# A change to a kernel

A Trainium2 kernel in Tile for eight cores. Each change is traced through the code before it is run; then its result is given, and at the end why.

## The reference

~~~python
import jax, jax.numpy as jnp
from jax import lax
import numpy as np
D_MODEL = 1024
BATCH = 1
SEQ = 1024
DEPTH = 1
CHUNK = 64
D_RNN = 1280
N_LRU_BLOCKS = 16
LRU_BLOCK = D_RNN // N_LRU_BLOCKS
CONV_WIDTH = 4
LRU_C = 8.0
N_HEADS = 16
N_KV_HEADS = 4
HEAD_DIM = 64
Q_GROUP = N_HEADS // N_KV_HEADS
WINDOW = 128
WINDOW_CHUNKS = WINDOW // CHUNK
D_ATTN = N_HEADS * HEAD_DIM
D_KV = N_KV_HEADS * HEAD_DIM
D_FF = ((-(-8 * D_MODEL // 3)) + 255) // 256 * 256
RMS_EPS = 1e-6
IN_SPLITS = [D_RNN, D_RNN, D_ATTN, D_KV, D_KV, D_MODEL, D_MODEL]
D_IN = sum(IN_SPLITS)
kernel_name = "hybrid_rglru_swa_sink_alibi_sandwich"
def rms_norm(x, g):
    xf = x.astype(jnp.float32)
    y = xf * lax.rsqrt(jnp.mean(xf * xf, axis=-1, keepdims=True) + RMS_EPS)
    return (y * g.astype(jnp.float32)).astype(x.dtype)
def _lru_combine(left, right):
    a_l, b_l = left
    a_r, b_r = right
    return a_l * a_r, a_r * b_l + b_r
def rg_lru_branch(u, conv_w, conv_b, w_rg, b_rg, w_ig, b_ig, lru_lambda):
    B, S, _ = u.shape
    u = lax.conv_general_dilated(
        u, conv_w[:, None, :].astype(u.dtype), window_strides=(1,),
        padding=[(CONV_WIDTH - 1, 0)], dimension_numbers=("NWC", "WIO", "NWC"),
        feature_group_count=D_RNN) + conv_b
    ub = u.reshape(B, S, N_LRU_BLOCKS, LRU_BLOCK)
    r = jax.nn.sigmoid(jnp.einsum("bsnc,ncd->bsnd", ub, w_rg).reshape(B, S, D_RNN) + b_rg)
    i = jax.nn.sigmoid(jnp.einsum("bsnc,ncd->bsnd", ub, w_ig).reshape(B, S, D_RNN) + b_ig)
    log_a = -LRU_C * r.astype(jnp.float32) * jax.nn.softplus(-lru_lambda.astype(jnp.float32))
    a = jnp.exp(log_a)
    b = jnp.sqrt(-jnp.expm1(2.0 * log_a)) * (i * u).astype(jnp.float32)
    _, h = lax.associative_scan(_lru_combine, (a, b), axis=1)
    return h.astype(u.dtype)
def _shift_chunks(t, s):
    if s == 0:
        return t
    pad = [(0, 0), (s, 0)] + [(0, 0)] * (t.ndim - 2)
    return jnp.pad(t, pad)[:, : t.shape[1]]
def sliding_window_sink_attention(q, k, v, attn_sinks):
    B, S, _ = q.shape
    NC = S // CHUNK
    KB = WINDOW_CHUNKS * CHUNK
    q = q.reshape(B, NC, CHUNK, N_KV_HEADS, Q_GROUP, HEAD_DIM)
    k = k.reshape(B, NC, CHUNK, N_KV_HEADS, HEAD_DIM)
    v = v.reshape(B, NC, CHUNK, N_KV_HEADS, HEAD_DIM)
    kb = jnp.concatenate([_shift_chunks(k, s) for s in reversed(range(WINDOW_CHUNKS))], axis=2)
    vb = jnp.concatenate([_shift_chunks(v, s) for s in reversed(range(WINDOW_CHUNKS))], axis=2)
    scale = HEAD_DIM ** -0.5
    scores = jnp.einsum("bcqkgd,bcskd->bckgqs", q, kb).astype(jnp.float32) * scale
    slopes = jnp.exp2(-8.0 * (jnp.arange(N_HEADS, dtype=jnp.float32) + 1.0) / N_HEADS)
    qi = jnp.arange(CHUNK)[:, None]
    kj = jnp.arange(KB)[None, :]
    dist = jnp.abs(qi + (WINDOW_CHUNKS - 1) * CHUNK - kj).astype(jnp.float32)
    alibi = (-slopes[:, None, None] * dist).reshape(N_KV_HEADS, Q_GROUP, CHUNK, KB)
    scores = scores + alibi
    src_chunk = jnp.arange(NC)[:, None] - (WINDOW_CHUNKS - 1) + kj // CHUNK
    valid = src_chunk >= 0
    scores = jnp.where(valid[None, :, None, None, None, :], scores, -jnp.inf)
    sink = jnp.broadcast_to(attn_sinks.astype(jnp.float32).reshape(1, 1, N_KV_HEADS, Q_GROUP, 1, 1),
                            scores.shape[:-1] + (1,))
    probs = jax.nn.softmax(jnp.concatenate([scores, sink], axis=-1), axis=-1)[..., :-1]
    out = jnp.einsum("bckgqs,bcskd->bcqkgd", probs.astype(v.dtype), vb)
    return out.reshape(B, S, D_ATTN)
def setup_float32(seed: int = 0) -> dict:
    key = jax.random.key(0)
    ks = jax.random.split(key, 24)
    f32 = jnp.float32
    L = DEPTH
    def nrm(k, shape, fan_in):
        return jax.random.normal(k, shape, f32) * (fan_in ** -0.5)
    def gain(k, shape):
        return 1.0 + 0.05 * jax.random.normal(k, shape, f32)
    u = jax.random.uniform(ks[9], (L, D_RNN), f32, 0.9, 0.999)
    a0 = u ** (1.0 / LRU_C)
    lru_lambda = jnp.log(a0) - jnp.log1p(-a0)
    return {
        "x": jax.random.normal(ks[0], (BATCH, SEQ, D_MODEL), f32),
        "norm_pre_mix": gain(ks[1], (L, D_MODEL)),
        "w_in": nrm(ks[2], (L, D_MODEL, D_IN), D_MODEL),
        "conv_w": nrm(ks[3], (L, CONV_WIDTH, D_RNN), CONV_WIDTH),
        "conv_b": 0.02 * jax.random.normal(ks[4], (L, D_RNN), f32),
        "w_rg": nrm(ks[5], (L, N_LRU_BLOCKS, LRU_BLOCK, LRU_BLOCK), LRU_BLOCK),
        "b_rg": 0.02 * jax.random.normal(ks[6], (L, D_RNN), f32),
        "w_ig": nrm(ks[7], (L, N_LRU_BLOCKS, LRU_BLOCK, LRU_BLOCK), LRU_BLOCK),
        "b_ig": 0.02 * jax.random.normal(ks[8], (L, D_RNN), f32),
        "lru_lambda": lru_lambda,
        "attn_sinks": 0.5 * jax.random.normal(ks[10], (L, N_HEADS), f32),
        "w_lru_br": nrm(ks[11], (L, D_RNN, D_MODEL), D_RNN),
        "w_attn_br": nrm(ks[12], (L, D_ATTN, D_MODEL), D_ATTN),
        "b_gate": 0.02 * jax.random.normal(ks[13], (L, 2 * D_MODEL), f32),
        "w_out": nrm(ks[14], (L, D_MODEL, D_MODEL), D_MODEL),
        "norm_post_mix": gain(ks[15], (L, D_MODEL)),
        "norm_pre_ffn": gain(ks[16], (L, D_MODEL)),
        "w_ffn_gate": nrm(ks[17], (L, D_MODEL, D_FF), D_MODEL),
        "w_ffn_up": nrm(ks[18], (L, D_MODEL, D_FF), D_MODEL),
        "w_ffn_down": nrm(ks[19], (L, D_FF, D_MODEL), D_FF),
        "norm_post_ffn": gain(ks[20], (L, D_MODEL)),
    }
def reference_float32(x, norm_pre_mix, w_in, conv_w, conv_b, w_rg, b_rg, w_ig, b_ig, lru_lambda,
              attn_sinks, w_lru_br, w_attn_br, b_gate, w_out, norm_post_mix,
              norm_pre_ffn, w_ffn_gate, w_ffn_up, w_ffn_down, norm_post_ffn):
    bounds = [0] + [int(c) for c in np.cumsum(IN_SPLITS)]
    for l in range(DEPTH):
        h = rms_norm(x, norm_pre_mix[l])
        proj = h @ w_in[l]
        lru_u, lru_y, q, k, v, g_lru_pre, g_attn_pre = [
            proj[..., bounds[j]:bounds[j + 1]] for j in range(len(IN_SPLITS))]
        g_lru = jax.nn.sigmoid(g_lru_pre + b_gate[l, :D_MODEL])
        g_attn = jax.nn.sigmoid(g_attn_pre + b_gate[l, D_MODEL:])
        lru_h = rg_lru_branch(lru_u, conv_w[l], conv_b[l], w_rg[l], b_rg[l],
                              w_ig[l], b_ig[l], lru_lambda[l])
        lru_out = lru_h * jax.nn.gelu(lru_y)
        attn_out = sliding_window_sink_attention(q, k, v, attn_sinks[l])
        merged = g_lru * (lru_out @ w_lru_br[l]) + g_attn * (attn_out @ w_attn_br[l])
        mix = merged @ w_out[l]
        x = x + rms_norm(mix, norm_post_mix[l])
        h = rms_norm(x, norm_pre_ffn[l])
        f = (jax.nn.silu(h @ w_ffn_gate[l]) * (h @ w_ffn_up[l])) @ w_ffn_down[l]
        x = x + rms_norm(f, norm_post_ffn[l])
    return x
_drawn_inputs = setup_float32
def setup_float32(seed=0):
    import zlib
    import numpy as np
    out = dict(_drawn_inputs(seed))
    spreads = {}
    factors = {'b_rg': 8.0, 'b_ig': 8.0, 'b_gate': 8.0}
    for name, (base, spread) in spreads.items():
        noise = np.random.default_rng([zlib.crc32(name.encode()), seed]).standard_normal(out[name].shape)
        drawn = base * np.exp(spread * noise) if base else spread * noise
        out[name] = __import__('jax').numpy.asarray(drawn.astype(out[name].dtype))
    for name, factor in factors.items():
        out[name] = (out[name] * factor).astype(out[name].dtype)
    return out
def setup_inputs():
    return {k: jnp.asarray(v).astype(jnp.bfloat16) for k, v in setup_float32(0).items()}
def reference(**inputs):
    out = reference_float32(**{k: v.astype(jnp.float32) for k, v in inputs.items()})
    return jax.tree.map(lambda v: v.astype(jnp.bfloat16), out)
~~~

## The kernel

This version passes the check below. Parts that the changes do not touch are left out, as marked.

~~~python
import numpy as np
import ml_dtypes
from concourse import mybir, bass
from concourse.libnrt import PhysicalAddress, logical_to_physical_core_id
from concourse.replica_groups import get_dma_mask_from_physical
F32 = mybir.dt.float32
BF = mybir.dt.bfloat16
ACT = mybir.ActivationFunctionType
ALU = mybir.AluOpType
AX = mybir.AxisListType
ALL = [list(range(8))]
CORES = ("core_a", "core_b", "hbm")
EPS = 1e-6
ENG = mybir.EngineType
def input_shard_spec():
    return {
        "x": (None, CORES, None),
        "conv_w": (None, None, CORES),
        "conv_b": (None, CORES),
        "b_rg": (None, CORES),
        "b_ig": (None, CORES),
        "lru_lambda": (None, CORES),
        "w_rg": (None, CORES, None, None),
        "w_ig": (None, CORES, None, None),
        "attn_sinks": (None, CORES),
    }
def kernel(tc, ins, outs):
    with tc.manual_schedule(engines={ENG.PE, ENG.Activation, ENG.DVE, ENG.SP, ENG.Pool}):
        body(tc, ins, outs)
def body(tc, ins, outs):
# ... lines 31 to 50 left out
    def sdma(dst, src, depth=4):
        i = nc.sync.dma_start(out=dst, in_=src)
        if len(stream) >= depth:
            tc.add_manual_dep(i.ins, stream[-depth].ins.name,
                              mybir.DependencyInfo(mybir.DependencyClass.Sync, mybir.DependencyReason.DATA), reason="pace")
        stream.append(i)
        return i
# ... lines 58 to 63 left out
    ):
        turn = {"big": 0, "sml": 0}
        def psbig(name):
            turn["big"] += 1
            return pp.tile([128, 1024], F32, name=name, offset=(turn["big"] - 1) % 3 * 4096)
        def psat(name, slot):
            return pp.tile([128, 1024], F32, name=name, offset=slot * 4096)
        def bank(name, b, shape=(128, 512), dt=F32):
            return pp.tile(list(shape), dt, name=name, offset=b * 2048)
        def psml(name, shape=(128, 512), dt=F32):
            turn["sml"] += 1
            return bank(name, 6 + turn["sml"] % 2, shape, dt)
        wph = tc.sbuf_pool(name="ph1", bufs=1)
        p1 = wph.__enter__()
        def t1_(name, shape, dt, **kw):
            return p1.tile(list(shape), dt, name=name, **kw)
        win = {}
        WN = {"u0": 128, "mix": 128, "q": 128, "y0": 128, "v": 64, "g0": 128, "g1": 128}
        for nm in ("u0", "mix", "q", "y0"):
            win[nm] = t1_("win_" + nm, (128, 8, WN[nm]), BF)
        hown = [t1_("hown%d" % a, (128, 2, 128), BF) for a in range(4)]
        acc0 = t1_("acc0", (128, 1024), F32, tag="acc", bufs=2)
        wgt = t1_("wgt", (128, 6, 128), BF)
        qT = t1_("qT", (64, 8, 2, 2, 64), BF)
        kT = t1_("kT", (64, 1024), BF)
        uc0, uc1 = t1_("uc0", (128, 1024), BF), t1_("uc1", (128, 1024), BF)
        tr0 = t1_("tr0", (128, 1024), F32)
        tri1 = t1_("tri1", (64, 1024), F32)
        gzt = t1_("gzt", (128, 2, 1024), BF, tag="sb", bufs=2)
        gz = [gzt[:, j, :] for j in range(2)]
        sb_0 = t1_("sb0", (128, 8, 128), F32, tag="sb", bufs=2)
        V1, V2 = t1_("V1", (128, 8, 64), BF), t1_("V2", (128, 9, 64), BF)
        ti0 = t1_("ti0", (128, 1024), BF)
        bb1 = t1_("bb1", (64, 1024), BF)
        a0 = t1_("a0", (128, 1024), F32)
        a1 = t1_("a1", (64, 1024), F32)
        y0, y1 = t1_("y0", (128, 1024), BF), t1_("y1", (64, 1024), BF)
        xo = cp.tile([128, 1024], BF, name="xo")
        nc.sync.dma_start(out=xo[:], in_=ins["x"][0, :, :])
        ident = cp.tile([128, 128], BF, name="ident")
        nc.scalar.dma_start(out=ident[:], in_=t_id[:, :])
        grow = cp.tile([8, 2, 128], BF, name="grow")
        nc.gpsimd.dma_start(out=grow[:, 0, :], in_=ins["norm_pre_mix"][0, :].rearrange("(k p) -> k p", p=128))
        nc.gpsimd.dma_start(out=grow[:, 1, :], in_=ins["norm_pre_ffn"][0, :].rearrange("(k p) -> k p", p=128))
        ones = cp.tile([128, 128], BF, name="ones")
        nc.gpsimd.memset(ones[:], 1.0)
        eps = cp.tile([128, 1], F32, name="eps")
        nc.vector.memset(eps[:], EPS)
        warm = cp.tile([128, 512], BF, name="warm")
        nc.vector.memset(warm[:], 0.0)
        for j in range(2):
            nc.vector.memset(gz[j], 0.0)
        nc.vector.memset(wgt[:], 0.0)
        nc.vector.memset(uc1[:], 0.0)
        dum = cp.tile([128, 1], F32, name="dum")
        def preload(func):
            nc.scalar.activation(dum[:], eps[:], func)
        preload(ACT.Sqrt)
        pid = nc.sync.partition_id()
        kvh = pid // 2
        for nm in ("v", "g0", "g1"):
            win[nm] = t1_("win_" + nm, (128, 8, WN[nm]), BF)
        def wld(nm, lo, n, start, eng=None):
            return (eng or nc.sync).dma_start(out=win[nm][:, :, lo:lo + n],
                                       in_=w_in[0, :, bass.ds(start, n)].rearrange("(k p) n -> p k n", p=128))
        wld("u0", 0, 128, pid * 160)
        wld("mix", 0, 32, pid * 160 + 1280 + 128)
        wld("mix", 32, 32, pid * 160 + 128)
        wld("mix", 64, 64, kvh * 64 + 3584)
        parf = cp.tile([128, 2, 8], F32, name="parf")
        nc.gpsimd.memset(parf[:], 0.0)
        prow = cp.tile([8, 160], BF, name="prow")
        nc.gpsimd.dma_start(out=prow[0:4, :], in_=ins["conv_w"][0, :, :])
        for j, nm in enumerate(["conv_b", "b_rg", "b_ig", "lru_lambda"]):
            nc.gpsimd.dma_start(out=prow[4 + j:5 + j, :], in_=ins[nm][0:1, :])
        sink = cp.tile([128, 1], BF, name="sink")
        def wgt_load(eng, g):
            w = ins[("w_rg", "w_ig")[g]]
            eng.dma_start(out=wgt[0:80, 2 * g, 0:80], in_=w[0, 0, :, :])
            eng.dma_start(out=wgt[80:128, 2 * g, 80:128], in_=w[0, 1, 0:48, 0:48])
            eng.dma_start(out=wgt[32:64, 2 * g + 1, 80:128], in_=w[0, 1, 48:80, 0:48])
            eng.dma_start(out=wgt[80:128, 4, 32 * g:32 * g + 32], in_=w[0, 1, 0:48, 48:80])
            eng.dma_start(out=wgt[32:64, 5, 32 * g:32 * g + 32], in_=w[0, 1, 48:80, 48:80])
        for j, nm in enumerate(("norm_post_mix", "norm_post_ffn")):
            nc.gpsimd.dma_start(out=gzt[0:1, j, :], in_=ins[nm][0:1, :])
        brow = cp.tile([2, 128], BF, name="brow")
        for j in range(2):
            nc.sync.dma_start(out=brow[j:j + 1, :], in_=ins["b_gate"][0:1, bass.ds(pid * 128 + j * 1024, 128)])
        nslope = cp.tile([128, 1], F32, name="nslope")
        nc.sync.dma_start(out=nslope[:], in_=t_slope[bass.ds(pid, 1), :].rearrange("a p -> p a"))
        erep = cp.tile([128, 128], BF, name="erep")
        nc.sync.dma_start(out=erep[:], in_=t_rep[bass.ds(pid, 1), :, :].rearrange("a p c -> (a p) c"))
        for h in range(2):
            nc.sync.dma_start(out=sink[h * 64:(h + 1) * 64, :], in_=ins["attn_sinks"][0:1, h:h + 1].broadcast_to([64, 1]))
        dst = cp.tile([128, 2, 128], F32, name="dst")
        def rstd_of(ssq, name, bias=None, pool=cp):
            sd = pool.tile([128, 1], F32, name=name + "_sd")
            nc.scalar.activation(sd[:], ssq, ACT.Sqrt, scale=1.0 / 1024.0, bias=(bias if bias is not None else eps[:, 0:1]))
            r = pool.tile([128, 1], F32, name=name + "_r")
            nc.vector.reciprocal(r[:], sd[:])
            return r
        junk = cp.tile([128, 1024], BF, name="junk")
        ssq = cp.tile([128, 2], F32, name="ssq")
        bsq = cp.tile([128, 1], F32, name="bsq")
        nc.vector.scalar_tensor_tensor(junk[:, 512:], xo[:, 512:], 1.0, xo[:, 512:], ALU.mult, ALU.mult, accum_out=ssq[:, 0:1])
        nc.scalar.activation(junk[:, 0:512], xo[:, 0:512], ACT.Square, accum_out=ssq[:, 1:2])
        nc.vector.tensor_scalar(bsq[:], ssq[:, 0:1], 1.0 / 1024.0, EPS, ALU.mult, ALU.add)
        rs = rstd_of(ssq[:, 1:2], "n1", bias=bsq[:, 0:1])
        nc.scalar.dma_start(out=dst[:], in_=t_dist[:, :, :])
# ... lines 173 to 179 left out
        gcol = cp.tile([128, 2, 8], BF, name="gcol")
        nc.vector.tensor_copy(gcol[:], gps[:])
        gmix, gpre = gcol[:, 0, :], gcol[:, 1, :]
        gcf = cp.tile([128, 8], F32, name="gcf")
        nc.gpsimd.tensor_copy(gcf[:], gpre)
        NQ = 4
        KQ = 8 // NQ
# ... lines 187 to 192 left out
        for a in range(NQ):
# ... lines 194 to 196 left out
            if a in (1, 3):
                nc.tensor.matmul(wup[:], lhsT=warm[:, 0:128], rhs=warm[:], start=True, stop=True)
            hlast = nc.vector.tensor_tensor(hown[a][:], pt[:], gmix[:, a * KQ:(a + 1) * KQ].unsqueeze(2).broadcast_to([128, KQ, 128]), ALU.mult)
            hT.append(p1.tile([128, 8, KQ, 128], BF, name="hT%d" % a))
        with tc.collective(replica_groups=ALL, shared_outs=[h[:] for h in hT], sems=NQ) as cc:
# ... lines 202 to 204 left out
            for a in range(NQ):
                cc.wait_inc(s[a], n[a], acquire=[hT[a][:]])
        prp = psml("prp", (128, 2, 8), BF)
        nc.tensor.transpose(prp[:, 0, :], prow[:, 0:128], ident[0:8, 0:8])
        nc.tensor.transpose(prp[0:64, 1, :], prow[:, 96:160], ident[0:8, 0:8])
        nc.vector.tensor_copy(parf[:, 0, :], prp[:, 0, :])
        nc.vector.tensor_copy(parf[32:64, 1, :], prp[32:64, 1, :])
        bgp = psml("bgp", (128, 2), BF)
        nc.tensor.transpose(bgp[:], brow[:], ident[0:2, 0:2])
        bgf = cp.tile([128, 2], F32, name="bgf")
        nc.vector.tensor_copy(bgf[:], bgp[:])
        sc = cp.tile([128, 2, 8], F32, name="sc")
        c2 = cp.tile([128, 2, 4], F32, name="c2")
        lo = cp.tile([64, 4], F32, name="lo")
        lam = parf[:, :, 7]
        nc.vector.tensor_scalar(sc[:, :, 0], lam, -1.0, None, ALU.mult)
        nc.vector.tensor_tensor(sc[:, :, 1], sc[:, :, 0], lam, ALU.max)
        nc.scalar.activation(sc[:, :, 2], sc[:, :, 1], ACT.Exp, scale=-1.0)
        nc.scalar.activation(sc[:, :, 3], sc[:, :, 2], ACT.Ln, bias=1.0)
        nc.vector.tensor_scalar(sc[:, :, 4], sc[:, :, 0], 0.0, None, ALU.max)
        nc.vector.tensor_tensor(sc[:, :, 5], sc[:, :, 4], sc[:, :, 3], ALU.add)
        nc.vector.tensor_scalar(c2[:, :, 0], sc[:, :, 5], 2.0, None, ALU.mult)
        nc.vector.tensor_scalar(c2[:, :, 1], sc[:, :, 5], -4.0, None, ALU.mult)
        nc.vector.tensor_scalar(c2[:, :, 2:4], parf[:, :, 5:7], 0.5, None, ALU.mult)
        nc.vector.tensor_copy(lo[0:32, 0:3], c2[32:64, 1, 0:3])
        nc.vector.tensor_copy(lo[32:64, 2:3], c2[32:64, 1, 3:4])
        sinkf = cp.tile([128, 1], F32, name="sinkf")
        nc.gpsimd.tensor_copy(sinkf[:], sink[:])
        bias = cp.tile([128, 2, 128], F32, name="bias")
        bias0 = cp.tile([128, 2, 128], F32, name="bias0")
        for b in (bias, bias0):
            nc.gpsimd.tensor_scalar(b[:], dst[:], nslope[:, 0:1], 1.0, ALU.mult, ALU.mult)
        nc.gpsimd.memset(bias0[:, 0, 64:128], -1e30)
        ls1 = p1.tile([128, 1024], BF, name="ls1")
        nc.gpsimd.memset(ls1[:], 0.0)
        nc.gpsimd.memset(V2[:, 0:1, :], 0.0)
        nc.gpsimd.memset(V2[:, 8:9, :], 0.0)
        qd = wld("q", 0, 128, pid * 128 + 2560)
        tc.add_manual_dep(qd.ins, hlast.ins.name, mybir.DependencyInfo(mybir.DependencyClass.Sync, mybir.DependencyReason.DATA), reason="behind the gather")
        wld("v", 0, 64, kvh * 64 + 3840)
        wld("y0", 0, 128, pid * 160 + 1280)
        wld("g0", 0, 128, pid * 128 + 4096)
        wld("g1", 0, 128, pid * 128 + 5120)
        wgt_load(nc.sync, 0)
        watt = wpd.tile([128, 8, 1024], BF, name="watt", offset=0)
        wl0 = wpd.tile([128, 8, 1024], BF, name="wl0", offset=16384)
        wl1 = wpd.tile([128, 2, 1024], BF, name="wl1", offset=32768)
        wout = wpo.tile([128, 8, 1024], BF, name="wout", offset=0)
# ... lines 253 to 262 left out
        NPRE = 6
        def gu_load(j, pool):
            i, which = j // 2, j % 2
            t = pool.tile([128, 8, 256], BF, name="gu%d" % j)
            src = ins[("w_ffn_gate", "w_ffn_up")[which]][0, :, i * 256:(i + 1) * 256].rearrange("(k p) n -> p k n", p=128)
            for h in range(2):
                sdma(t[:, 4 * h:4 * h + 4, :], src[:, 4 * h:4 * h + 4, :])
            gu[j] = t
        for j in range(NPRE):
            gu_load(j, wpf)
        def hrhs(k, lo_, hi_):
            return hT[k // KQ][:, lo_:hi_, k % KQ, :]
        def proj_q(ps, nm, a):
            for hf in range(2):
                for k in range(a * KQ, (a + 1) * KQ):
                    nc.tensor.matmul(ps[:, hf * 512:(hf + 1) * 512], lhsT=win[nm][:, k, :],
                                     rhs=hrhs(k, hf * 4, (hf + 1) * 4), start=(k == 0), stop=(k == 7))
        def proj(name, nm):
            ps = psbig(name)
            for hf in range(2):
                for k in range(8):
                    nc.tensor.matmul(ps[:, hf * 512:(hf + 1) * 512], lhsT=win[nm][:, k, :],
                                     rhs=hrhs(k, hf * 4, (hf + 1) * 4), start=(k == 0), stop=(k == 7))
            return ps
        psu, psm, psq = psbig("psu"), psbig("psm"), psbig("psq")
        gposts = []
        for j in range(2):
            gp = pp.tile([128, 1024], F32, name="gp%d" % j, offset=(8192, 12288)[j])
            for hf in range(2):
                nc.tensor.matmul(gp[:, hf * 512:(hf + 1) * 512], lhsT=ones[:], rhs=gz[j][:, hf * 512:(hf + 1) * 512], start=True, stop=True)
            g = cp.tile([128, 1024], BF, name="gpost%d" % j)
# ... lines 294 to 299 left out
        for a in range(NQ):
            proj_q(psq, "q", a)
        preload(ACT.Gelu_apprx_tanh)
        def conv_act(ps, r, t, acc):
            nc.scalar.activation(acc[r, :], ps[r, :], ACT.Identity, scale=parf[r, t, 3:4], bias=parf[r, t, 4:5])
        def conv_dve(ps, r, t, u, acc):
            cw = lambda k: parf[r, t, k:k + 1]
            for s in (1, 2):
                nc.vector.scalar_tensor_tensor(acc[r, s:], ps[r, 0:1024 - s], cw(3 - s), acc[r, s:], ALU.mult, ALU.add)
            nc.vector.scalar_tensor_tensor(u[r, 3:], ps[r, 0:1021], cw(0), acc[r, 3:], ALU.mult, ALU.add)
            nc.vector.tensor_copy(u[r, 0:3], acc[r, 0:3])
        R0, R1, L = slice(0, 128), slice(32, 64), slice(0, 32)
        acc1 = p1.tile([128, 1024], F32, name="acc1", tag="acc", bufs=2)
        conv_act(psu, R0, 0, acc0)
        nc.scalar.activation(kT[:], psm[64:128, :], ACT.Copy)
        nc.scalar.activation(y1[32:64, :], psm[0:32, :], ACT.Gelu_apprx_tanh)
        conv_act(psm, R1, 1, acc1)
        conv_dve(psu, R0, 0, uc0, acc0)
        conv_dve(psm, R1, 1, uc1, acc1)
        for h in range(2):
            nc.scalar.activation(qT[:, :, :, h, :], psq[h * 64:(h + 1) * 64, :].rearrange("p (j c q) -> p j c q", j=8, c=2), ACT.Copy, scale=0.125)
        preload(ACT.Exp)
        psv = psml("psv")
        for t in range(8):
            for k in range(8):
                nc.tensor.matmul(psv[:, t * 64:(t + 1) * 64], lhsT=hT[k // KQ][:, t, k % KQ, :], rhs=win["v"][:, k, :], start=(k == 0), stop=(k == 7))
        nc.scalar.activation(V1[:], psv[:].rearrange("p (t d) -> p t d", t=8), ACT.Copy)
        nc.gpsimd.tensor_copy(V2[0:64, 0:8, :], V1[0:64])
        nc.gpsimd.tensor_copy(V2[64:128, 1:9, :], V1[64:128])
        def proj_hf(ps, nm, hf, ks=range(8)):
            for k in ks:
                nc.tensor.matmul(ps[:, hf * 512:(hf + 1) * 512], lhsT=win[nm][:, k, :],
                                 rhs=hrhs(k, hf * 4, (hf + 1) * 4), start=(k == 0), stop=(k == 7))
        asend = p1.tile([128, 8, 128], BF, name="asend")
        gsend = p1.tile([128, 2, 8, 128], BF, name="gsend")
        sbs, nms = [], []
        def scores(bt):
            pss = psbig("pss%d" % bt)
            for ci in range(8):
                c = bt * 8 + ci
                lq = qT[:, c // 2, c % 2, :, :]
                if c % 2:
                    nc.tensor.matmul(pss[:, ci * 128:(ci + 1) * 128], lhsT=lq, rhs=kT[:, (c - 1) * 64:(c + 1) * 64], start=True, stop=True)
                else:
                    pc = max(c - 1, 0)
                    nc.tensor.matmul(pss[:, ci * 128:ci * 128 + 64], lhsT=lq, rhs=kT[:, c * 64:(c + 1) * 64], start=True, stop=True)
                    nc.tensor.matmul(pss[:, ci * 128 + 64:(ci + 1) * 128], lhsT=lq, rhs=kT[:, pc * 64:(pc + 1) * 64], start=True, stop=True)
            sb = sb_0 if bt == 0 else t1_("sb1", (128, 8, 128), F32, tag="sb", bufs=2)
            p4 = pss[:].rearrange("p (j c k) -> p j c k", j=4, c=2)
            s4 = sb[:].rearrange("p (j c) k -> p j c k", c=2)
            lo_ = 0
            if bt == 0:
                nc.vector.tensor_tensor(s4[:, 0, :, :], p4[:, 0, :, :], bias0[:], ALU.add)
                lo_ = 1
            nc.vector.tensor_tensor(s4[:, lo_:, :, :], p4[:, lo_:, :, :], bias[:].unsqueeze(1).broadcast_to([128, 4 - lo_, 2, 128]), ALU.add)
            mx = p1.tile([128, 8], F32, name="mx%d" % bt)
            nc.vector.tensor_reduce(mx[:], sb[:], axis=AX.X, op=ALU.max)
            nm = p1.tile([128, 8], F32, name="nm%d" % bt)
            nc.vector.tensor_scalar(nm[:], mx[:], sinkf[:, 0:1], -1.0, ALU.max, ALU.mult)
            nc.gpsimd.tensor_tensor(sb[:], sb[:], nm[:].unsqueeze(2).broadcast_to([128, 8, 128]), ALU.add)
            sbs.append(sb)
            nms.append(nm)
        psy = psat("psy", 2)
        scores(0)
        proj_hf(psy, "y0", 0, range(0, 4))
        scores(1)
        def gate_mm(name, ps, w0, w1):
            for hf in range(2):
                cs = slice(hf * 512, (hf + 1) * 512)
                nc.tensor.matmul(ps[:, cs], lhsT=wgt[:, w0, :], rhs=uc0[:, cs], start=True, stop=False)
                nc.tensor.matmul(ps[:, cs], lhsT=wgt[:, w1, :], rhs=uc1[:, cs], start=False, stop=True)
        th1 = p1.tile([128, 1024], F32, name="th1", tag="sb", bufs=2)
        pgr, pgi, pg1 = psat("pgr", 3), psat("pgi", 0), psat("pg1", 1)
        gate_mm("r", pgr, 0, 1)
        gate_mm("i", pgi, 2, 3)
        proj_hf(psy, "y0", 0, range(4, 8))
        gate_mm("1", pg1, 4, 5)
        proj_hf(psy, "y0", 1)
        pbs, dens = [], []
        def exps(bt):
            pb = p1.tile([128, 8, 128], BF, name="pb%d" % bt, tag="pb", bufs=2)
            den = p1.tile([128, 8], F32, name="den%d" % bt)
            es = p1.tile([128, 8], F32, name="es%d" % bt)
            nc.scalar.activation(pb[:], sbs[bt][:], ACT.Exp)
            nc.scalar.activation(es[:], nms[bt][:], ACT.Exp, bias=sinkf[:, 0:1])
            pbs.append(pb)
            dens.append((den, es))
        def pden(bt):
            den, es = dens[bt]
            nc.vector.tensor_reduce(den[:], pbs[bt][:], axis=AX.X, op=ALU.add)
        def pmul(bt):
            den, es = dens[bt]
            nc.vector.tensor_tensor(den[:], den[:], es[:], ALU.add)
            nc.vector.reciprocal(es[:], den[:])
            nc.vector.tensor_tensor(pbs[bt][:], pbs[bt][:], es[:].unsqueeze(2).broadcast_to([128, 8, 128]), ALU.mult)
        def ptrans(bt):
            ptp = psml("ptp%d" % bt, (128, 8, 128), BF)
            for ci in range(8):
                nc.tensor.transpose(ptp[:, ci, :], pbs[bt][:, ci, :], ident[:])
            pT = p1.tile([128, 8, 128], BF, name="pT%d" % bt, tag="pT", bufs=2)
            nc.vector.tensor_copy(pT[:], ptp[:])
            return pT
        def pv(bt, pT, part):
            pso = psml("pso%d%d" % (bt, part))
            for ci in range(4):
                c = bt * 8 + part * 4 + ci
                vt = V1[:, c // 2, :] if c % 2 else V2[:, c // 2, :]
                nc.tensor.matmul(pso[0:64, ci * 128:(ci + 1) * 128], lhsT=vt, rhs=pT[:, part * 4 + ci, :], start=True, stop=True)
            for h in range(2):
                o = asend[h * 64:(h + 1) * 64, 4 * bt + 2 * part:4 * bt + 2 * part + 2, :].rearrange("p s (c q) -> p (s c) q", c=2)
                i = pso[0:64, :].rearrange("p (c x) -> p c x", c=4)[:, :, h * 64:(h + 1) * 64]
                nc.scalar.activation(o, i, ACT.Copy)
        asq0 = p1.tile([128, 1024], F32, name="asq0", tag="acc", bufs=2)
        asq1 = p1.tile([64, 1024], F32, name="asq1", tag="acc", bufs=2)
        s0 = p1.tile([128, 1024], BF, name="s0", tag="s", bufs=2)
        s1 = p1.tile([64, 1024], BF, name="s1", tag="s", bufs=2)
        ls0 = p1.tile([128, 1024], BF, name="ls0")
        nc.scalar.activation(tr0[:], pgr[:], ACT.Tanh, scale=0.5, bias=c2[:, 0, 2:3])
        nc.scalar.activation(ti0[:], pgi[:], ACT.Tanh, scale=0.5, bias=c2[:, 0, 3:4])
        exps(0)
        nc.scalar.activation(tri1[:], pg1[0:64, :], ACT.Tanh, scale=0.5, bias=lo[:, 2:3])
        nc.scalar.activation(a0[:], tr0[:], ACT.Exp, scale=c2[:, 0, 1:2], bias=c2[:, 0, 1:2])
        exps(1)
        nc.scalar.activation(tr0[:], tr0[:], ACT.Tanh, scale=c2[:, 0, 0:1], bias=c2[:, 0, 0:1])
        nc.scalar.activation(a1[R1, :], tri1[L, :], ACT.Exp, scale=lo[L, 1:2], bias=lo[L, 1:2])
        nc.vector.scalar_tensor_tensor(ti0[:], ti0[:], 1.0, uc0[:], ALU.add, ALU.mult)
        nc.gpsimd.tensor_tensor(asq0[:], a0[:], ti0[:], ALU.mult)
        nc.gpsimd.tensor_tensor(ti0[:], asq0[:], ti0[:], ALU.add)
        psg0, psg1 = psat("psg0", 0), psat("psg1", 1)
        proj_hf(psg0, "g0", 0)
        pden(0)
        pmul(0)
        pden(1)
        pT0 = ptrans(0)
        proj_hf(psg0, "g0", 1, range(0, 6))
        pv(0, pT0, 0)
        pv(0, pT0, 1)
        nc.scalar.activation(th1[R1, :], tri1[L, :], ACT.Tanh, scale=lo[L, 0:1], bias=lo[L, 0:1])
        preload(ACT.Sqrt)
        nc.scalar.activation(s0[:], tr0[:], ACT.Sqrt)
        pmul(1)
        nc.vector.scalar_tensor_tensor(bb1[R1, :], tri1[R1, :], 1.0, uc1[R1, :], ALU.add, ALU.mult)
        nc.gpsimd.tensor_tensor(asq1[R1, :], a1[R1, :], bb1[R1, :], ALU.mult)
        nc.gpsimd.tensor_tensor(bb1[R1, :], asq1[R1, :], bb1[R1, :], ALU.add)
        proj_hf(psg0, "g0", 1, range(6, 8))
        proj_hf(psg1, "g1", 0, range(0, 1))
        pT1 = ptrans(1)
        proj_hf(psg1, "g1", 0, range(1, 6))
        pv(1, pT1, 0)
        pv(1, pT1, 1)
        nc.scalar.activation(s1[R1, :], th1[R1, :], ACT.Sqrt)
        nc.vector.tensor_tensor(ti0[:], ti0[:], s0[:], ALU.mult)
        nc.vector.tensor_tensor_scan(ls0[:], a0[:], ti0[:], 0.0, ALU.mult, ALU.add)
        preload(ACT.Gelu_apprx_tanh)
        nc.scalar.activation(y0[:], psy[:], ACT.Gelu_apprx_tanh)
        preload(ACT.Sigmoid)
        proj_hf(psg1, "g1", 0, range(6, 8))
        proj_hf(psg1, "g1", 1)
        nc.vector.tensor_tensor(bb1[R1, :], bb1[R1, :], s1[R1, :], ALU.mult)
        nc.vector.tensor_tensor_scan(ls1[R1, :], a1[R1, :], bb1[R1, :], 0.0, ALU.mult, ALU.add)
        nc.vector.tensor_tensor(ls1[R1, :], ls1[R1, :], y1[R1, :], ALU.mult)
        nc.vector.tensor_tensor(ls0[:], ls0[:], y0[:], ALU.mult)
        for j, pg in enumerate((psg0, psg1)):
            nc.scalar.activation(gsend[:, j, :, :], pg[:].rearrange("p (s t) -> p s t", s=8), ACT.Sigmoid, bias=bgf[:, j:j + 1])
        recA = cp.tile([128, 8, 128], BF, name="recA")
        recL0 = cp.tile([128, 8, 128], BF, name="recL0")
        recL1 = cp.tile([128, 8, 128], BF, name="recL1")
        recG = [cp.tile([128, 8, 128], BF, name="recG%d" % j) for j in range(2)]
        with tc.collective(replica_groups=ALL, shared_outs=[recA[:], recL0[:], recL1[:], recG[0][:], recG[1][:]], sems=5) as cc:
# ... lines 469 to 478 left out
            def psa_mm(ms):
                for m in ms:
                    for k in range(8):
                        nc.tensor.matmul(psA[m // 4][:, (m % 4) * 128:(m % 4 + 1) * 128], lhsT=watt[:, k, m * 128:(m + 1) * 128],
                                         rhs=recA[:, k, :], start=(k == 0), stop=(k == 7))
# ... lines 484 to 487 left out
            ls1r = p1.tile([128, 8, 128], BF, name="ls1r", tag="pb", bufs=2)
# ... lines 489 to 496 left out
        with tc.sbuf_pool(name="ph2", bufs=1, reuse_waits="tile") as p2:
# ... lines 498 to 500 left out
            rl1 = p2.tile([128, 2, 128], BF, name="rl1")
            rl1b = p2.tile([128, 2, 128], BF, name="rl1b")
# ... lines 503 to 507 left out
            for hf in range(2):
                sl = slice(hf * 4, hf * 4 + 4)
                t = p2.tile([128, 512], F32, name="t1_%d" % hf, tag="f", bufs=4)[:].rearrange("p (m t) -> p m t", m=4)
# ... lines 511 to 514 left out
            def psl_mm(ms, ks):
                for m in ms:
                    cs = slice(m * 128, (m + 1) * 128)
                    for k in ks:
                        nc.tensor.matmul(psL[m // 4][:, (m % 4) * 128:(m % 4 + 1) * 128], lhsT=(wl0[:, k, cs] if k < 8 else wl1[:, k - 8, cs]),
                                         rhs=(recL0[:, k, :] if k < 8 else rl1[:, k - 8, :]), start=False, stop=(k == 9 and m % 4 == 3))
# ... lines 521 to 523 left out
            for hf in range(2):
                sl = slice(hf * 4, hf * 4 + 4)
                t2 = p2.tile([128, 512], F32, name="t2_%d" % hf, tag="f", bufs=4)[:].rearrange("p (m t) -> p m t", m=4)
                g = p2.tile([128, 4, 128], BF, name="mg%d" % hf)
# ... lines 528 to 530 left out
            PARTS = ((0, 256), (256, 512), (512, 768), (768, 1024))
            PARTF = ((0, 512), (512, 768), (768, 1024))
# ... lines 533 to 538 left out
            wdA = wpd.tile([128, 22, 512], BF, name="wdA", offset=0)
            wdB = wpd.tile([128, 22, 256], BF, name="wdB", offset=22 * 1024)
            wdC = p2.tile([128, 22, 256], BF, name="wdC")
# ... lines 542 to 546 left out
            H = [slice(0, 512), slice(512, 1024)]
            def part_norm(ps, gain, name, parts):
                last = len(parts) - 1
                ss = p2.tile([128, 4], F32, name=name + "_ss")
                bs = p2.tile([128, 4], F32, name=name + "_bs")
                A = p2.tile([128, 1024], F32, name=name + "_A", tag="A", bufs=1)
# ... lines 553 to 561 left out
            xb = [p2.tile([128, 256], BF, name="xb%d" % a) for a in range(4)]
            ss2 = p2.tile([128, 4], F32, name="ss2")
            bs2 = p2.tile([128, 1], F32, name="bs2")
# ... lines 565 to 570 left out
            for a in range(4):
# ... lines 572 to 574 left out
                h = p2.tile([128, 2, 128], BF, name="h2%d" % a)
# ... lines 576 to 585 left out
            dhi = p2.tile([128, 128], BF, name="dhi")
            dlo = p2.tile([128, 128], BF, name="dlo")
            nc.vector.tensor_scalar(dhi[:], ident[:], r2[:, 0:1], None, ALU.mult)
            nc.vector.scalar_tensor_tensor(dlo[:], ident[:], r2[:, 0:1], dhi[:], ALU.mult, ALU.subtract)
            r2b = p2.tile([128, 128], F32, name="r2b")
            def spread_r2():
                psR = bank("psR", 4, (128, 128))
                nc.tensor.matmul(psR[:], lhsT=ones[:], rhs=dhi[:], start=True, stop=False)
                nc.tensor.matmul(psR[:], lhsT=ones[:], rhs=dlo[:], start=False, stop=True)
                nc.vector.tensor_copy(r2b[:], psR[:])
            preload(ACT.Silu)
            x2 = p2.tile([128, 1024], F32, name="x2")
            oall = [wpo.tile([128, 8, 512], BF, name="oall%d" % a, offset=a * 8192) for a in range(2)]
# ... lines 599 to 601 left out
            for gi, g0 in enumerate(range(0, 22, 4)):
# ... lines 603 to 616 left out
                sg = p2.tile([128, 512], F32, name="sg", tag="f", bufs=4)
                uu = p2.tile([128, 512], F32, name="uu", tag="f", bufs=4)
# ... lines 619 to 621 left out
                aT = p2.tile([128, nm_, 128], BF, name="aT%d" % gi)
# ... lines 623 to 633 left out
            ob = [p2.tile([128, 512], BF, name="ob%d" % a) for a in range(2)]
# ... lines 635 to 658 left out
~~~

## The check

Each version is built for the chip and then run in the instruction-level simulator with its race detector on. The run must end, and the outputs must be finite and agree with the reference within bounds. A version can fail by a data race, a semaphore race, a deadlock, NaN or inf, wrong values, a read of memory that it has not written, or a refusal by the build. The simulator fills memory that was never written with NaN and refuses most reads of bytes that still belong to an earlier tile. Tile gives a tile its slot at its first write; tiles of one tag take their slots in the order in which the code first writes them, while other ready work may be reordered; a deadlock over slots is found when the kernel is built.

## Change 1, to the kernel above

~~~diff
--- before.py
+++ after.py
@@ -82,13 +82,18 @@
         for nm in ("u0", "mix", "q", "y0"):
             win[nm] = t1_("win_" + nm, (128, 8, WN[nm]), BF)
         hown = [t1_("hown%d" % a, (128, 2, 128), BF) for a in range(4)]
-        acc0 = t1_("acc0", (128, 1024), F32, tag="acc", bufs=2)
-        wgt = t1_("wgt", (128, 6, 128), BF)
+        acc0 = t1_("acc0", (128, 1024), F32, tag="acc", bufs=1)
+        wst = t1_("wst", (128, 2, 160), BF)
+        wrp = t1_("wrp", (128, 2, 80), BF)
+        wC = t1_("wC", (128, 2, 4, 128), BF)
+        wB = t1_("wB", (128, 2, 640), BF)
+        wD = t1_("wD", (128, 2, 128), BF)
         qT = t1_("qT", (64, 8, 2, 2, 64), BF)
         kT = t1_("kT", (64, 1024), BF)
-        uc0, uc1 = t1_("uc0", (128, 1024), BF), t1_("uc1", (128, 1024), BF)
+        uc0, ucP = t1_("uc0", (128, 1024), BF), t1_("ucP", (128, 256), BF)
+        up, accP = t1_("up", (128, 260), F32), t1_("accP", (128, 256), F32)
         tr0 = t1_("tr0", (128, 1024), F32)
-        tri1 = t1_("tri1", (64, 1024), F32)
+        triP = t1_("triP", (128, 512), F32)
         gzt = t1_("gzt", (128, 2, 1024), BF, tag="sb", bufs=2)
         gz = [gzt[:, j, :] for j in range(2)]
         sb_0 = t1_("sb0", (128, 8, 128), F32, tag="sb", bufs=2)
@@ -96,7 +101,6 @@
         ti0 = t1_("ti0", (128, 1024), BF)
         bb1 = t1_("bb1", (64, 1024), BF)
         a0 = t1_("a0", (128, 1024), F32)
-        a1 = t1_("a1", (64, 1024), F32)
         y0, y1 = t1_("y0", (128, 1024), BF), t1_("y1", (64, 1024), BF)
         xo = cp.tile([128, 1024], BF, name="xo")
         nc.sync.dma_start(out=xo[:], in_=ins["x"][0, :, :])
@@ -113,8 +117,8 @@
         nc.vector.memset(warm[:], 0.0)
         for j in range(2):
             nc.vector.memset(gz[j], 0.0)
-        nc.vector.memset(wgt[:], 0.0)
-        nc.vector.memset(uc1[:], 0.0)
+        nc.vector.memset(wst[:], 0.0)
+        nc.vector.memset(up[0:32, 0:3], 0.0)
         dum = cp.tile([128, 1], F32, name="dum")
         def preload(func):
             nc.scalar.activation(dum[:], eps[:], func)
@@ -131,19 +135,18 @@
         wld("mix", 32, 32, pid * 160 + 128)
         wld("mix", 64, 64, kvh * 64 + 3584)
         parf = cp.tile([128, 2, 8], F32, name="parf")
-        nc.gpsimd.memset(parf[:], 0.0)
         prow = cp.tile([8, 160], BF, name="prow")
+        prow4 = cp.tile([8, 4, 32], BF, name="prow4")
         nc.gpsimd.dma_start(out=prow[0:4, :], in_=ins["conv_w"][0, :, :])
         for j, nm in enumerate(["conv_b", "b_rg", "b_ig", "lru_lambda"]):
             nc.gpsimd.dma_start(out=prow[4 + j:5 + j, :], in_=ins[nm][0:1, :])
         sink = cp.tile([128, 1], BF, name="sink")
         def wgt_load(eng, g):
             w = ins[("w_rg", "w_ig")[g]]
-            eng.dma_start(out=wgt[0:80, 2 * g, 0:80], in_=w[0, 0, :, :])
-            eng.dma_start(out=wgt[80:128, 2 * g, 80:128], in_=w[0, 1, 0:48, 0:48])
-            eng.dma_start(out=wgt[32:64, 2 * g + 1, 80:128], in_=w[0, 1, 48:80, 0:48])
-            eng.dma_start(out=wgt[80:128, 4, 32 * g:32 * g + 32], in_=w[0, 1, 0:48, 48:80])
-            eng.dma_start(out=wgt[32:64, 5, 32 * g:32 * g + 32], in_=w[0, 1, 48:80, 48:80])
+            eng.dma_start(out=wst[0:80, g, 0:80], in_=w[0, 0, :, :])
+            eng.dma_start(out=wst[80:128, g, 80:160], in_=w[0, 1, 0:48, :])
+            for j in range(4):
+                eng.dma_start(out=wrp[32 * j:32 * j + 32, g, :], in_=w[0, 1, 48:80, :])
         for j, nm in enumerate(("norm_post_mix", "norm_post_ffn")):
             nc.gpsimd.dma_start(out=gzt[0:1, j, :], in_=ins[nm][0:1, :])
         brow = cp.tile([2, 128], BF, name="brow")
@@ -155,6 +158,7 @@
         nc.sync.dma_start(out=erep[:], in_=t_rep[bass.ds(pid, 1), :, :].rearrange("a p c -> (a p) c"))
         for h in range(2):
             nc.sync.dma_start(out=sink[h * 64:(h + 1) * 64, :], in_=ins["attn_sinks"][0:1, h:h + 1].broadcast_to([64, 1]))
+        wgt_load(nc.sync, 0)
         dst = cp.tile([128, 2, 128], F32, name="dst")
         def rstd_of(ssq, name, bias=None, pool=cp):
             sd = pool.tile([128, 1], F32, name=name + "_sd")
@@ -206,16 +210,15 @@
                 cc.wait_inc(s[a], n[a], acquire=[hT[a][:]])
         prp = psml("prp", (128, 2, 8), BF)
         nc.tensor.transpose(prp[:, 0, :], prow[:, 0:128], ident[0:8, 0:8])
-        nc.tensor.transpose(prp[0:64, 1, :], prow[:, 96:160], ident[0:8, 0:8])
-        nc.vector.tensor_copy(parf[:, 0, :], prp[:, 0, :])
-        nc.vector.tensor_copy(parf[32:64, 1, :], prp[32:64, 1, :])
+        nc.vector.tensor_copy(prow4[:], prow[:, 128:160].unsqueeze(1).broadcast_to([8, 4, 32]))
+        nc.tensor.transpose(prp[:, 1, :], prow4[:].rearrange("p j c -> p (j c)"), ident[0:8, 0:8])
+        nc.vector.tensor_copy(parf[:], prp[:])
         bgp = psml("bgp", (128, 2), BF)
         nc.tensor.transpose(bgp[:], brow[:], ident[0:2, 0:2])
         bgf = cp.tile([128, 2], F32, name="bgf")
         nc.vector.tensor_copy(bgf[:], bgp[:])
         sc = cp.tile([128, 2, 8], F32, name="sc")
         c2 = cp.tile([128, 2, 4], F32, name="c2")
-        lo = cp.tile([64, 4], F32, name="lo")
         lam = parf[:, :, 7]
         nc.vector.tensor_scalar(sc[:, :, 0], lam, -1.0, None, ALU.mult)
         nc.vector.tensor_tensor(sc[:, :, 1], sc[:, :, 0], lam, ALU.max)
@@ -226,12 +229,13 @@
         nc.vector.tensor_scalar(c2[:, :, 0], sc[:, :, 5], 2.0, None, ALU.mult)
         nc.vector.tensor_scalar(c2[:, :, 1], sc[:, :, 5], -4.0, None, ALU.mult)
         nc.vector.tensor_scalar(c2[:, :, 2:4], parf[:, :, 5:7], 0.5, None, ALU.mult)
-        nc.vector.tensor_copy(lo[0:32, 0:3], c2[32:64, 1, 0:3])
-        nc.vector.tensor_copy(lo[32:64, 2:3], c2[32:64, 1, 3:4])
+        nc.vector.tensor_copy(wB[:].rearrange("p g (j x) -> p g j x", j=4)[:, :, :, 0:32], wst[:, :, 128:160].unsqueeze(2).broadcast_to([128, 2, 4, 32]))
         sinkf = cp.tile([128, 1], F32, name="sinkf")
         nc.gpsimd.tensor_copy(sinkf[:], sink[:])
         bias = cp.tile([128, 2, 128], F32, name="bias")
         bias0 = cp.tile([128, 2, 128], F32, name="bias0")
+        for w in (wC, wB, wD):
+            nc.gpsimd.memset(w[:], 0.0)
         for b in (bias, bias0):
             nc.gpsimd.tensor_scalar(b[:], dst[:], nslope[:, 0:1], 1.0, ALU.mult, ALU.mult)
         nc.gpsimd.memset(bias0[:, 0, 64:128], -1e30)
@@ -239,13 +243,16 @@
         nc.gpsimd.memset(ls1[:], 0.0)
         nc.gpsimd.memset(V2[:, 0:1, :], 0.0)
         nc.gpsimd.memset(V2[:, 8:9, :], 0.0)
+        for j in range(4):
+            r = slice(32 * j, 32 * j + 32)
+            nc.gpsimd.tensor_copy(wC[r, :, j, 80:128], wrp[r, :, 0:48])
+            nc.gpsimd.tensor_copy(wD[r, :, r], wrp[r, :, 48:80])
         qd = wld("q", 0, 128, pid * 128 + 2560)
         tc.add_manual_dep(qd.ins, hlast.ins.name, mybir.DependencyInfo(mybir.DependencyClass.Sync, mybir.DependencyReason.DATA), reason="behind the gather")
         wld("v", 0, 64, kvh * 64 + 3840)
         wld("y0", 0, 128, pid * 160 + 1280)
         wld("g0", 0, 128, pid * 128 + 4096)
         wld("g1", 0, 128, pid * 128 + 5120)
-        wgt_load(nc.sync, 0)
         watt = wpd.tile([128, 8, 1024], BF, name="watt", offset=0)
         wl0 = wpd.tile([128, 8, 1024], BF, name="wl0", offset=16384)
         wl1 = wpd.tile([128, 2, 1024], BF, name="wl1", offset=32768)
@@ -309,21 +316,24 @@
             nc.vector.scalar_tensor_tensor(u[r, 3:], ps[r, 0:1021], cw(0), acc[r, 3:], ALU.mult, ALU.add)
             nc.vector.tensor_copy(u[r, 0:3], acc[r, 0:3])
         R0, R1, L = slice(0, 128), slice(32, 64), slice(0, 32)
-        acc1 = p1.tile([128, 1024], F32, name="acc1", tag="acc", bufs=2)
         conv_act(psu, R0, 0, acc0)
+        nc.scalar.activation(up[0:32, 3:259], psm[32:64, 0:256], ACT.Copy)
+        for j in range(1, 4):
+            nc.scalar.activation(up[32 * j:32 * j + 32, 0:259], psm[32:64, 256 * j - 3:256 * j + 256], ACT.Copy)
         nc.scalar.activation(kT[:], psm[64:128, :], ACT.Copy)
         nc.scalar.activation(y1[32:64, :], psm[0:32, :], ACT.Gelu_apprx_tanh)
-        conv_act(psm, R1, 1, acc1)
         conv_dve(psu, R0, 0, uc0, acc0)
-        conv_dve(psm, R1, 1, uc1, acc1)
+        nc.vector.tensor_scalar(accP[:], up[:, 3:259], parf[:, 1, 3:4], parf[:, 1, 4:5], ALU.mult, ALU.add)
+        for k in (2, 1, 0):
+            nc.vector.scalar_tensor_tensor(accP[:] if k else ucP[:], up[:, k:k + 256], parf[:, 1, k:k + 1], accP[:], ALU.mult, ALU.add)
         for h in range(2):
             nc.scalar.activation(qT[:, :, :, h, :], psq[h * 64:(h + 1) * 64, :].rearrange("p (j c q) -> p j c q", j=8, c=2), ACT.Copy, scale=0.125)
-        preload(ACT.Exp)
         psv = psml("psv")
         for t in range(8):
             for k in range(8):
                 nc.tensor.matmul(psv[:, t * 64:(t + 1) * 64], lhsT=hT[k // KQ][:, t, k % KQ, :], rhs=win["v"][:, k, :], start=(k == 0), stop=(k == 7))
         nc.scalar.activation(V1[:], psv[:].rearrange("p (t d) -> p t d", t=8), ACT.Copy)
+        preload(ACT.Exp)
         nc.gpsimd.tensor_copy(V2[0:64, 0:8, :], V1[0:64])
         nc.gpsimd.tensor_copy(V2[64:128, 1:9, :], V1[64:128])
         def proj_hf(ps, nm, hf, ks=range(8)):
@@ -361,19 +371,23 @@
             nms.append(nm)
         psy = psat("psy", 2)
         scores(0)
+        scores(1)
+        def gate_mm(ps, g):
+            for hf in range(2):
+                cs = slice(hf * 512, (hf + 1) * 512)
+                nc.tensor.matmul(ps[:, cs], lhsT=wst[:, g, 0:128], rhs=uc0[:, cs], start=True, stop=False)
+                for j in (2 * hf, 2 * hf + 1):
+                    nc.tensor.matmul(ps[:, 256 * j:256 * j + 256], lhsT=wC[:, g, j, :], rhs=ucP[:], start=False, stop=(j % 2 == 1))
+        pgr, pgi, pg1 = psat("pgr", 3), psat("pgi", 0), psat("pg1", 1)
+        gate_mm(pgr, 0)
+        gate_mm(pgi, 1)
         proj_hf(psy, "y0", 0, range(0, 4))
-        scores(1)
-        def gate_mm(name, ps, w0, w1):
-            for hf in range(2):
-                cs = slice(hf * 512, (hf + 1) * 512)
-                nc.tensor.matmul(ps[:, cs], lhsT=wgt[:, w0, :], rhs=uc0[:, cs], start=True, stop=False)
-                nc.tensor.matmul(ps[:, cs], lhsT=wgt[:, w1, :], rhs=uc1[:, cs], start=False, stop=True)
-        th1 = p1.tile([128, 1024], F32, name="th1", tag="sb", bufs=2)
-        pgr, pgi, pg1 = psat("pgr", 3), psat("pgi", 0), psat("pg1", 1)
-        gate_mm("r", pgr, 0, 1)
-        gate_mm("i", pgi, 2, 3)
+        for g in range(2):
+            o = pg1[:, 256 * g:256 * g + 256]
+            for j in range(4):
+                nc.tensor.matmul(o, lhsT=wB[:, g, 128 * j:128 * j + 128], rhs=uc0[:, 256 * j:256 * j + 256], start=(j == 0), stop=False)
+            nc.tensor.matmul(o, lhsT=wD[:, g, :], rhs=ucP[:], start=False, stop=True)
         proj_hf(psy, "y0", 0, range(4, 8))
-        gate_mm("1", pg1, 4, 5)
         proj_hf(psy, "y0", 1)
         pbs, dens = [], []
         def exps(bt):
@@ -409,19 +423,25 @@
                 o = asend[h * 64:(h + 1) * 64, 4 * bt + 2 * part:4 * bt + 2 * part + 2, :].rearrange("p s (c q) -> p (s c) q", c=2)
                 i = pso[0:64, :].rearrange("p (c x) -> p c x", c=4)[:, :, h * 64:(h + 1) * 64]
                 nc.scalar.activation(o, i, ACT.Copy)
-        asq0 = p1.tile([128, 1024], F32, name="asq0", tag="acc", bufs=2)
-        asq1 = p1.tile([64, 1024], F32, name="asq1", tag="acc", bufs=2)
-        s0 = p1.tile([128, 1024], BF, name="s0", tag="s", bufs=2)
-        s1 = p1.tile([64, 1024], BF, name="s1", tag="s", bufs=2)
+        asq0 = p1.tile([128, 1024], F32, name="asq0", tag="acc", bufs=1)
+        a1 = p1.tile([128, 1024], F32, name="a1", tag="sb", bufs=2)
+        a1P, th1, asq1 = (p1.tile([128, 256], F32, name=n) for n in ("a1P", "th1", "asq1"))
+        bbP, s1 = (p1.tile([128, 256], BF, name=n) for n in ("bbP", "s1"))
+        s0 = p1.tile([128, 1024], BF, name="s0", tag="s", bufs=1)
         ls0 = p1.tile([128, 1024], BF, name="ls0")
         nc.scalar.activation(tr0[:], pgr[:], ACT.Tanh, scale=0.5, bias=c2[:, 0, 2:3])
         nc.scalar.activation(ti0[:], pgi[:], ACT.Tanh, scale=0.5, bias=c2[:, 0, 3:4])
         exps(0)
-        nc.scalar.activation(tri1[:], pg1[0:64, :], ACT.Tanh, scale=0.5, bias=lo[:, 2:3])
+        for g in range(2):
+            nc.scalar.activation(triP[:, 256 * g:256 * g + 256], pg1[:, 256 * g:256 * g + 256], ACT.Tanh, scale=0.5, bias=c2[:, 1, 2 + g:3 + g])
         nc.scalar.activation(a0[:], tr0[:], ACT.Exp, scale=c2[:, 0, 1:2], bias=c2[:, 0, 1:2])
         exps(1)
         nc.scalar.activation(tr0[:], tr0[:], ACT.Tanh, scale=c2[:, 0, 0:1], bias=c2[:, 0, 0:1])
-        nc.scalar.activation(a1[R1, :], tri1[L, :], ACT.Exp, scale=lo[L, 1:2], bias=lo[L, 1:2])
+        nc.scalar.activation(a1P[:], triP[:, 0:256], ACT.Exp, scale=c2[:, 1, 1:2], bias=c2[:, 1, 1:2])
+        nc.scalar.activation(th1[:], triP[:, 0:256], ACT.Tanh, scale=c2[:, 1, 0:1], bias=c2[:, 1, 0:1])
+        preload(ACT.Sqrt)
+        nc.scalar.activation(s0[:], tr0[:], ACT.Sqrt)
+        nc.scalar.activation(s1[:], th1[:], ACT.Sqrt)
         nc.vector.scalar_tensor_tensor(ti0[:], ti0[:], 1.0, uc0[:], ALU.add, ALU.mult)
         nc.gpsimd.tensor_tensor(asq0[:], a0[:], ti0[:], ALU.mult)
         nc.gpsimd.tensor_tensor(ti0[:], asq0[:], ti0[:], ALU.add)
@@ -434,20 +454,18 @@
         proj_hf(psg0, "g0", 1, range(0, 6))
         pv(0, pT0, 0)
         pv(0, pT0, 1)
-        nc.scalar.activation(th1[R1, :], tri1[L, :], ACT.Tanh, scale=lo[L, 0:1], bias=lo[L, 0:1])
-        preload(ACT.Sqrt)
-        nc.scalar.activation(s0[:], tr0[:], ACT.Sqrt)
         pmul(1)
-        nc.vector.scalar_tensor_tensor(bb1[R1, :], tri1[R1, :], 1.0, uc1[R1, :], ALU.add, ALU.mult)
-        nc.gpsimd.tensor_tensor(asq1[R1, :], a1[R1, :], bb1[R1, :], ALU.mult)
-        nc.gpsimd.tensor_tensor(bb1[R1, :], asq1[R1, :], bb1[R1, :], ALU.add)
+        nc.vector.scalar_tensor_tensor(bbP[:], triP[:, 256:512], 1.0, ucP[:], ALU.add, ALU.mult)
+        nc.gpsimd.tensor_tensor(asq1[:], a1P[:], bbP[:], ALU.mult)
+        nc.gpsimd.tensor_tensor(bbP[:], asq1[:], bbP[:], ALU.add)
+        for j in range(4):
+            nc.gpsimd.tensor_copy(a1[R1, 256 * j:256 * j + 256], a1P[32 * j:32 * j + 32, :])
         proj_hf(psg0, "g0", 1, range(6, 8))
         proj_hf(psg1, "g1", 0, range(0, 1))
         pT1 = ptrans(1)
         proj_hf(psg1, "g1", 0, range(1, 6))
         pv(1, pT1, 0)
         pv(1, pT1, 1)
-        nc.scalar.activation(s1[R1, :], th1[R1, :], ACT.Sqrt)
         nc.vector.tensor_tensor(ti0[:], ti0[:], s0[:], ALU.mult)
         nc.vector.tensor_tensor_scan(ls0[:], a0[:], ti0[:], 0.0, ALU.mult, ALU.add)
         preload(ACT.Gelu_apprx_tanh)
@@ -455,7 +473,8 @@
         preload(ACT.Sigmoid)
         proj_hf(psg1, "g1", 0, range(6, 8))
         proj_hf(psg1, "g1", 1)
-        nc.vector.tensor_tensor(bb1[R1, :], bb1[R1, :], s1[R1, :], ALU.mult)
+        for j in range(4):
+            nc.vector.tensor_tensor(bb1[R1, 256 * j:256 * j + 256], bbP[32 * j:32 * j + 32, :], s1[32 * j:32 * j + 32, :], ALU.mult)
         nc.vector.tensor_tensor_scan(ls1[R1, :], a1[R1, :], bb1[R1, :], 0.0, ALU.mult, ALU.add)
         nc.vector.tensor_tensor(ls1[R1, :], ls1[R1, :], y1[R1, :], ALU.mult)
         nc.vector.tensor_tensor(ls0[:], ls0[:], y0[:], ALU.mult)
~~~

### Trace

1. The hunks in order.
- Tiles: `acc` goes to one slot. `wgt`, `uc1`, `tri1`, `a1` are dropped; `wst`, `wrp`, `wC`, `wB`, `wD`, `ucP`, `up`, `accP`, `triP` are new.
- Memsets: `wst` and `up[0:32, 0:3]` replace `wgt` and `uc1`; the `parf` memset goes.
- `prow4` is added; `wgt_load` writes `wst` and `wrp`, and its g=0 call moves earlier.
- `prp`: the second transpose uses `prow4`; `parf` is copied whole; `lo` is removed.
- A Vector copy into `wB` is added after `c2`; then Pool memsets of `wC`, `wB`, `wD`; then Pool copies into `wC` and `wD`.
- The tail convolution is done in four 256-column pieces stacked on partitions; `preload(ACT.Exp)` moves.
- `gate_mm` and the `pg1` matmuls are rewritten; the `psy` piece moves.
- Tags: `a1` takes tag `sb`; `asq0` and `s0` have single slots; `a1P`, `th1`, `asq1`, `bbP`, `s1` are new.
- The tail's elementwise work runs on 128x256 and is unfolded into `a1[R1]` and `bb1[R1]`.

2. Space in p1, bytes per partition. Removed: wgt 1536, uc1 2048, the second acc slot 4096, tri1 4096, a1 4096, the second s slot 2048, total 17920. Added: wst 640, wrp 320, wC 2048, wB 2560, wD 512, ucP 512, up 1040, accP 1024, triP 2048, three F32 tiles 3072, two BF tiles 1024, total 14800. The pool shrinks.

3. Slots. Tag `acc`: acc0, then `asq0`. The last reads of acc0 are in `conv_dve(psu, R0, 0, uc0, acc0)`; asq0's first write on Pool needs `ti0` from `uc0`, which is later in any case. Tag `sb`: gzt, sb0, sb1, a1, the order of first writes. a1 takes the slot after sb0, whose last reader is the `exps(0)` activation on ScalarE. That reader waits for nothing that a1's copies produce. No cycle.

4. Parameters. `prow4[:]` is [8,4,32], a fourfold copy of prow columns 128:160. Its transpose puts tail channel c at partitions 32j+c. `nc.vector.tensor_copy(parf[:], prp[:])` reads both halves, both written by transposes over 128 partitions, so dropping the `parf` memset leaves no unwritten byte.

5. Tail convolution. For j=0, `up[0:32, 3:259]` takes psm columns 0:256 and columns 0:3 are zero. For j=1 the source is 253:512, for j=3 it is 765:1024; each is 259 columns into `0:259`. Column c holds time 256j+c-3. The tap `up[:, k:k + 256]` with `parf[:, 1, k:k + 1]` gives time x+k-3, the causal tap. k=3 starts accP, k=2 and 1 accumulate, k=0 writes `ucP`. Column 259 of `up` is never read. Values match the reference.

6. Gate loads. `wst` rows 0:80, columns 0:80 hold block 0; rows 80:128, columns 80:160 hold rows 0:48 of block 1; the rest is the memset's zero. `wrp` holds rows 48:80 of block 1 four times, all 128 partitions. Is g=1 loaded before its reads? No printed line calls `wgt_load` with 1; that call is in a left-out part, and the verdict does not rest on it.

7. `gate_mm`. For hf=0, j=0 and 1: one `start=True` matmul over 512 columns with `wst[:, g, 0:128]`, then `wC[:, g, j, :]` on columns 256j. wC's rows 32j..32j+31 are nonzero in columns 80:128 only, from `wC[r, :, j, 80:128], wrp[r, :, 0:48]`, so `ucP` contributes just its piece j. `stop` only at odd j has no effect on the data: the Trainium skill's PSUM page says that the last-matmul flag behaves as 0x0. For hf=1, j=2 and 3 alike. The order on Pool is memset of wC, then copies, so wC is right. wD likewise: `wD[r, :, r]` after its memset.

8. `pg1`. For g=0, columns 0:256: four matmuls with `wB[:, g, 128 * j:128 * j + 128]`, then wD. For g=1, columns 256:512 of the same bank: its start clears bits of g=0, which has already finished, and data stay. Layout of wB: the view j x has x=160, so the copy lands at 160j..160j+31, which is column 32j of the 128-wide slice j. For j=3, 480..511 lies in slice 384..511. The other columns of each slice have to be zero. The intended map is right.

9. Who writes wB, and in which order? The copy is
`nc.vector.tensor_copy(wB[:].rearrange("p g (j x) -> p g j x", j=4)[:, :, :, 0:32], wst[:, :, 128:160]...)`, placed directly after the `c2` lines. Below it, after `sinkf`, `bias` and `bias0`, stands
`for w in (wC, wB, wD):` `nc.gpsimd.memset(w[:], 0.0)`.
So in code order the copy into wB comes first and the memset of the whole of wB second.
Could the memset run first, being on another engine? The two write the same bytes, and Tile records the write-after-write dependency in traced order, so Pool's memset waits for the Vector copy.
Is wB written again afterwards? The later Pool loop names only `wC[r, :, j, 80:128]` and `wD[r, :, r]`. No printed line writes wB after that, and the name is new in this diff.
Thus at the `pg1` matmuls all 640 columns of wB are 0 for both g.

10. Effect. The four wB matmuls add 0 to pg1. What remains is `wD` times `ucP`, that is rows 48:80 of block 1 into outputs 48:80. The 48 inputs from `uc0` rows 80:127 are missing: 60 percent of the contraction, for both gates, on 32 of each core's 160 LRU channels. The two tanh activations give finite wrong r and i; `a1P`, `bbP` and `ls1` follow. The weights are drawn with 80 as fan-in, so the missing term has a spread near sqrt(0.6) of the preactivation's input part. A fifth of the LRU channels is off by tens of percent.

11. Does something else fail earlier? The zeros are written bytes, so no NaN arises there. The wB copy reads all of `wst[:, :, 128:160]`, which the memset and the DMAs cover. Vector now waits there for the weight DMAs, issued earlier on sync for g=0; for data those wait only for the memset of wst, earlier on Vector. No cycle on the printed lines.

12. The unfold. `nc.gpsimd.tensor_copy(a1[R1, 256 * j:256 * j + 256], a1P[32 * j:32 * j + 32, :])` moves partitions at multiples of 32; the Trainium skill does not say that Pool may not. The `bb1` products take `bbP` and `s1` from the same start partition 32j, so both SBUF inputs lie in one quadrant. All of a1[R1] and bb1[R1] is written for j=0..3 before the scan.

13. ScalarE order: th1, then `preload(ACT.Sqrt)`, s0, s1. `s0` reads tr0 after its Tanh; `s1` reads th1 after its own. Moving the `psy` piece behind the gates changes only PE order; psy's bits start with k=0 as before.

14. Weighing. The certain fault, on every schedule, is the memset of wB after its copy; it gives finite wrong gates in the tail channels. The unseen load for g=1 stays a possibility only. What could save the version is a bound loose enough to absorb an error in a fifth of the LRU channels, diluted by the residual. Forecast: the run ends and the comparison with the reference fails.

Verdict before the run: it gives wrong values (chance of passing: 6 in 100).

### Result

The version gave wrong values.

~~~text
AssertionError: relative error 8.907497e-02 > 2e-2
assert 0.08907497161386344 < 0.02
~~~

## Trying a fix

Step 9 found it: Pool's memset clears `wB` after the Vector copy. Step 10's zeroed `pg1` terms give the finite relative error 0.08907497 against 2e-2. The memset must precede the copy; moving the copy leaves Pool's order unchanged.

~~~diff
--- before.py
+++ after.py
@@ -230,5 +230,4 @@
         nc.vector.tensor_scalar(c2[:, :, 1], sc[:, :, 5], -4.0, None, ALU.mult)
         nc.vector.tensor_scalar(c2[:, :, 2:4], parf[:, :, 5:7], 0.5, None, ALU.mult)
-        nc.vector.tensor_copy(wB[:].rearrange("p g (j x) -> p g j x", j=4)[:, :, :, 0:32], wst[:, :, 128:160].unsqueeze(2).broadcast_to([128, 2, 4, 32]))
         sinkf = cp.tile([128, 1], F32, name="sinkf")
         nc.gpsimd.tensor_copy(sinkf[:], sink[:])
@@ -237,4 +236,5 @@
         for w in (wC, wB, wD):
             nc.gpsimd.memset(w[:], 0.0)
+        nc.vector.tensor_copy(wB[:].rearrange("p g (j x) -> p g j x", j=4)[:, :, :, 0:32], wst[:, :, 128:160].unsqueeze(2).broadcast_to([128, 2, 4, 32]))
         for b in (bias, bias0):
             nc.gpsimd.tensor_scalar(b[:], dst[:], nslope[:, 0:1], 1.0, ALU.mult, ALU.mult)
~~~

The copy now lands at columns 160j of each gate's row, over zeros, so the four `wB` matmuls restore the 48 missing inputs. Vector newly waits for Pool's memset, but no printed Pool instruction before it needs a later Vector result. Space is unchanged. The g=1 load likely precedes the `wrp` reads, since the failing run gave finite values. The remaining risk is a smaller fault in the stacked tail hidden by this error; the recounted indices speak against it. Chance of passing: 93 in 100.

The patched version passed the check.

The pass confirms the forecast and cures the fault: the `wB` matmuls now read weights laid over zeros. The change is kept whole. Vector now waits at the copy for Pool's memset of `wB`, an order the data need. The printed lines show no second place to mend. That the g=1 load precedes the `wrp` reads was a guess at left-out lines, marked likely. The patch does rest on that load: the moved copy reads `wst` of both gates, and a load of g=1 behind it would leave zeros in `wB` for g=1. The pass bears out that the load comes before the copy. The patched version was not run on a chip.

## Why change 1 failed

A later write to the same bytes wins, and Tile keeps the traced order even across engines; the rule comes from its dependency tracking. Before the change, `nc.vector.memset(wgt[:], 0.0)` stood above every load into `wgt`, so no fill was wiped. A chip would compute the same wrong gates, since the ordered writes are part of the program (not run).

The trace in hindsight. The forecast was right, and by the right cause. Steps 9 and 10 decided it, and they hold.

One detail is false: step 1 calls `th1`, `asq1` and `s1` new, but the kernel already had them under the shared tags `sb`, `acc` and `s`; the change gives them smaller tiles of their own. Nothing in the forecast rests on that. The sums of step 2 recount to 17920 and 14800.

Step 6 left open a call of `wgt_load` for g=1 in left-out lines; the patched version has the same unseen lines and passes, which settles that doubt. The partition moves on Pool in step 12 are unchanged by the patch, so the check accepts them. The error size in step 10, "tens of percent", was an estimate for the channels, not for the output.

To carry over. When a change adds a tile that is zeroed whole and filled in part, check in code order that the fill follows the memset, also when the two run on different engines and stand some lines apart.
